# A change to a kernel

A Trainium2 kernel in raw Bass. Each change is traced through the code before it is run; then its result is given, and at the end why.

## The inputs

From the reference program:

~~~python
D_MODEL = 1024
BATCH = 1
SEQ = 512
DEPTH = 2
GRID_W = 64
CTX_LEN = 256
HEAD_DIM = 64
ROPE_BASE = 10000.0
EPS = 1e-6
NEG = -1e30
A_Q_HEADS = D_MODEL // (2 * HEAD_DIM)
A_KV_HEADS = 2
WINDOW = 128
BLOCK = 128
B_DV = 128
B_DK = 64
B_HEADS = D_MODEL // (2 * B_DV)
GATE_RANK = 16
GATE_TAU = 16.0
GLA_CHUNK = 64
C_HEADS = D_MODEL // HEAD_DIM
NA_ROWS = 8
NA_COLS = 16
NA_QCOLS = 16
NA_KCOLS = 32
D_FF = -(-8 * D_MODEL // (3 * 256)) * 256
A_Q = A_Q_HEADS * HEAD_DIM
A_KV = A_KV_HEADS * HEAD_DIM
B_QK = B_HEADS * B_DK
B_V = B_HEADS * B_DV
AB_SIZES = (A_Q, A_KV, A_KV, B_QK, B_QK, B_V, B_V, GATE_RANK, GATE_RANK)
AB_SPLITS = [int(s) for s in np.cumsum(AB_SIZES)[:-1]]
AB_IN = int(sum(AB_SIZES))
AB_OUT = A_Q + B_V
N_EVEN = (DEPTH + 1) // 2
N_ODD = DEPTH // 2
kernel_name = "hybrid_window_gla_natten_dit_block"
_drawn_inputs = setup_inputs
def setup_inputs(seed: int = 0) -> dict:
    key = jax.random.key(seed)
    ks = jax.random.split(key, 24)
    f32 = jnp.float32
    nrm = lambda k, shape, fan_in: jax.random.normal(k, shape, f32) * fan_in ** -0.5
    gain = lambda k, shape: 1.0 + 0.02 * jax.random.normal(k, shape, f32)
    return {
        "x": jax.random.normal(ks[0], (BATCH, SEQ, D_MODEL), f32),
        "c": jax.random.normal(ks[1], (BATCH, D_MODEL), f32),
        "ctx": jax.random.normal(ks[2], (BATCH, CTX_LEN, D_MODEL), f32),
        "c_ctx": jax.random.normal(ks[3], (D_MODEL,), f32),
        "w_mod": 0.5 * nrm(ks[4], (DEPTH, D_MODEL, 6 * D_MODEL), D_MODEL),
        "b_mod": 0.02 * jax.random.normal(ks[5], (DEPTH, 6 * D_MODEL), f32),
        "g_mix_pre": gain(ks[6], (DEPTH, D_MODEL)),
        "g_mix_post": gain(ks[7], (DEPTH, D_MODEL)),
        "g_ffn_pre": gain(ks[8], (DEPTH, D_MODEL)),
        "g_ffn_post": gain(ks[9], (DEPTH, D_MODEL)),
        "w_ffn_in": nrm(ks[10], (DEPTH, D_MODEL, 2 * D_FF), D_MODEL),
        "w_ffn_out": nrm(ks[11], (DEPTH, D_FF, D_MODEL), D_FF),
        "ab_w_in": nrm(ks[12], (N_EVEN, D_MODEL, AB_IN), D_MODEL),
        "ab_w_out": nrm(ks[13], (N_EVEN, AB_OUT, D_MODEL), AB_OUT),
        "a_sink": jax.random.normal(ks[14], (N_EVEN, A_Q_HEADS), f32),
        "gla_gate_f_w": nrm(ks[15], (N_EVEN, GATE_RANK, B_QK), GATE_RANK),
        "gla_gate_f_b": 0.1 * jax.random.normal(ks[16], (N_EVEN, B_QK), f32),
        "gla_gate_b_w": nrm(ks[17], (N_EVEN, GATE_RANK, B_QK), GATE_RANK),
        "gla_gate_b_b": 0.1 * jax.random.normal(ks[18], (N_EVEN, B_QK), f32),
        "gla_norm_g": gain(ks[19], (N_EVEN, B_V)),
        "na_w_in": nrm(ks[20], (N_ODD, D_MODEL, 3 * D_MODEL), D_MODEL),
        "na_w_out": nrm(ks[21], (N_ODD, D_MODEL, D_MODEL), D_MODEL),
        "na_rel_bias": 0.1 * jax.random.normal(ks[22], (N_ODD, C_HEADS, 2 * NA_ROWS - 1, 2 * NA_COLS - 1), f32),
    }
def setup_inputs(seed=0):
    import zlib
    import numpy as np
    out = dict(_drawn_inputs(seed))
    spreads = {}
    factors = {'g_mix_pre': 4.401,
     'g_mix_post': 7.03,
     'g_ffn_pre': 5.18,
     'g_ffn_post': 7.042,
     'a_sink': 64.0,
     'gla_gate_f_b': 5.285,
     'gla_gate_b_b': 6.475,
     'gla_norm_g': 8.0,
     'na_rel_bias': 8.0}
    for name, (base, spread) in spreads.items():
        noise = np.random.default_rng([zlib.crc32(name.encode()), seed]).standard_normal(out[name].shape)
        drawn = base * np.exp(spread * noise) if base else spread * noise
        out[name] = __import__('jax').numpy.asarray(drawn.astype(out[name].dtype))
    for name, factor in factors.items():
        out[name] = (out[name] * factor).astype(out[name].dtype)
    return out
~~~

## The kernel

This version passes the check below. Parts that the changes do not touch are left out, as marked.

~~~python
from contextlib import ExitStack
import numpy as np
import concourse.bass as bass
from concourse import mybir
F32, F32R, BF16 = mybir.dt.float32, mybir.dt.float32r, mybir.dt.bfloat16
ALU, ACT = mybir.AluOpType, mybir.ActivationFunctionType
AX = mybir.AxisListType.X
P = 128
D = 1024
KT = D // P
SEQ, CTX = 512, 256
LT, CT = SEQ // P, CTX // P
# ... lines 13 to 29 left out
RAW, RING = 3, 3
# ... lines 31 to 35 left out
L_TILES, C_TILES = list(range(LT)), list(range(LT, NT))
# ... lines 37 to 65 left out
def weight_units(a):
# ... lines 67 to 74 left out
    def ffn_in(name, l, js):
        begin(name)
        for j in js:
            fm(a["w_ffn_in"][l], [(0, j * P, P)])
            fm(a["w_ffn_in"][l], [(0, DFF + j * P, P)])
# ... lines 80 to 104 left out
    for half in range(2):
# ... lines 106 to 120 left out
    for half in range(2):
# ... lines 122 to 184 left out
def build(nc, a, out):
# ... lines 186 to 193 left out
        return sum(width for layout, _, width, _ in units[u] if layout != "bottom") * {"fm": KT, "four": 4}.get(units[u][0][0], 1)
# ... lines 195 to 204 left out
    with ExitStack() as ctx:
# ... lines 206 to 209 left out
        x_res = sb("x_res", [P, NT, D])
# ... lines 211 to 227 left out
        gate_b = sb("gate_b", [P, 2, D])
# ... lines 229 to 250 left out
        ssq_post, ms_post, rs_post = (sb(n, [P, 24]) for n in ("ssq_post", "ms_post", "rs_post"))
# ... lines 252 to 307 left out
        PS = ctx.enter_context(nc.psum_tensor("ps", [P, 8, 512], F32))
        def ps(bank, lo, hi, p0=0, p1=P):
            return PS[p0:p1].rearrange("p b n -> p (b n)")[:, bank * 512 + lo:bank * 512 + hi]
# ... lines 311 to 323 left out
        (gate_turned, gate_copied, gate_out, gate_in) = map(sem, ("gate_turned", "gate_copied", "gate_out", "gate_in"))
        (ctx_in, x_hi, x_full, x_lo) = map(sem, ("ctx_in", "x_hi", "x_full", "x_lo"))
        (pre_ssq, pre_ms, pre_rs, pre_xs, pre_tr, pre_full, pre_hi, pre_lo) = map(sem, (
            "pre_ssq", "pre_ms", "pre_rs", "pre_xs", "pre_tr", "pre_full", "pre_hi", "pre_lo"))
        (post_y, post_ssq, post_ms, post_rs, post_n, post_x) = map(sem, (
# ... lines 329 to 355 left out
        POST = {"out0L": 0, "out0C": 4, "fo0L": 6, "fo0C": 10, "out1L": 12, "fo1L": 16}
# ... lines 357 to 363 left out
        def wait_tm(eng, name, i, k_units):
            base, tiles = tm_base[name]
            if i == tiles - 1:
                eng.wait_ge(w_used, sp(name) + k_units)
            else:
                eng.wait_ge(tm_done, base + i + 1)
        def slot_free(eng, u):
# ... lines 371 to 374 left out
            if u >= RING:
                eng.wait_ge(w_used, u - RING + 1)
# ... lines 377 to 392 left out
        def gate_load(eng, j):
# ... lines 394 to 396 left out
            if gb_after[j]:
                eng.wait_ge(post_n, gb_after[j])
# ... lines 399 to 401 left out
            eng.dma_start(gate_b[:, 0:n], bass.AP(rows.tensor, rows.offset, [[0, P], [D, n], [1, D]]))\
                .then_inc(gate_in, 16)
# ... lines 404 to 432 left out
        def mod_load(eng, m):
            if m >= MOD_LATE:
                if mod_free(m):
                    eng.wait_ge(mod_acc, sums_done(mod_free(m) - 1))
                if m in (43, 91):
                    eng.wait_ge(pre_lo, PRE["mix1"] if m == 43 else PRE["ffn1L"] + LT)
# ... lines 439 to 462 left out
        def low_part(eng, u):
# ... lines 464 to 466 left out
            eng.tensor_tensor(w_lo[:, u % RING, 0:width], w_raw[:, u % RAW, 0:width],
                              w_hi[:, u % RING, 0:width].bitcast(F32), ALU.subtract).then_inc(low_ready(u)[0], 1)
# ... lines 469 to 498 left out
        gb_need = {"out0L": 1, "out0C": 1, "fo0L": 2, "fo0C": 2, "out1L": 3, "fo1L": 4}
# ... lines 500 to 503 left out
        def post_place(name, i):
            return x_res[:, LT + i % 2, :] if name in ("out1L", "fo1L") else full[:].rearrange("p k n -> p (k n)")
        def post_add(eng, name, i, t):
            eng.wait_ge(post_n, POST[name] + i + 1)
            eng.tensor_tensor(x_res[:, t, :], x_res[:, t, :], post_place(name, i), ALU.add).then_inc(post_x, 1)
# ... lines 509 to 514 left out
        def tm_bank(name, i):
            if name in (("fo0L", 0), ("fo1L", 0)):
                return (4, 6, 2, 0)[i]
            return {"out0L": (4, 6, 0, 2), "out0C": (4, 6), "v1L": (4, 6, 0, 2), "v1C": (4, 6)}.get(
                name, (4, 6, 0, 2) if name[0] in ("fo0L", "fo1L") else (0, 2, 4, 6))[i]
        def free_full(eng, name, i):
            if PRE[name] + i:
                eng.wait_ge(pre_lo, PRE[name] + max(0, i - 1) if name == "ffn1L" else PRE[name] + i)
            n_post = posts_before.get(name, 10 if i < LT else 12)
            if n_post:
                eng.wait_ge(post_x, n_post)
# ... lines 526 to 541 left out
        def _(sync):
# ... lines 543 to 596 left out
            for t in L_TILES[:-1]:
                sync.wait_ge(post_x, POST["fo1L"] + t + 1)
                sync.dma_start(out[0, t * P:(t + 1) * P, :], x_res[:, t, :]).then_inc(stored, 16)
# ... lines 600 to 605 left out
        def _(pool):
# ... lines 607 to 627 left out
            def root(ssq, m, r, width, n_done, s_ssq, s_ms, s_rs, sums=1):
                pool.wait_ge(s_ssq, sums * (n_done + 1))
                pool.tensor_scalar(m, ssq, 1.0 / width, EPS, ALU.mult, ALU.add).then_inc(s_ms, 1)
                pool.wait_ge(s_ms, n_done + 1)
                pool.tensor_tensor(r, m, half_neg[:, 0:m.shape[1]], ALU.pow).then_inc(s_rs, 1)
            def pre(name, i):
                n = PRE[name] + i
                root(ssq_pre[:, n:n + 1], ms_pre[:, n:n + 1], rs_pre[:, n:n + 1], D, n, pre_ssq, pre_ms, pre_rs)
            def post(name, i):
                n = POST[name] + i
                root(ssq_post[:, n:n + 1], ms_post[:, n:n + 1], rs_post[:, n:n + 1], D, n,
                     post_ssq, post_ms, post_rs)
            for i in range(NT):
                pre("mix0", i)
# ... lines 642 to 653 left out
            for i in range(LT):
                post("out0L", i)
                if i:
                    pre("ffn0L", i - 1)
            feed(sp("out0C"))
            pre("ffn0L", LT - 1)
            feed(sp(("fi0L", 0)) + RING - 1)
            for i in range(CT):
                post("out0C", i)
            for i in range(CT):
                pre("ffn0C", i)
            feed(sp("fi0C") + RING - 1)
            for j in range(2 * LT):
                if j == 0 or j % 2 and j < 2 * LT - 1:
                    post("fo0L", (j + 1) // 2)
                feed(sp("fi0C") + 2 * j + RING + 1)
                if j % 2:
                    pre("mix1", j // 2)
            feed(sp("qk1") + 1)
            for i in range(CT):
                post("fo0C", i)
            feed(sp("qk1") + RING - 1)
            for i in range(CT):
                pre("mix1", LT + i)
            feed(sp("out1L") - 1)
# ... lines 679 to 681 left out
            for p, (t, g, f) in enumerate(PAIRS[1]):
                if 4 <= p < 4 + 2 * RING:
                    half_feed(sp("out1L") + p // 2 - 2, p % 2)
                if p == 0:
                    pool.wait_ge(rel_in, 16 * 32)
                for x in range(2):
                    if p:
                        pool.wait_ge(at_r, 2 * (PAIR0[1] + p - 1) + x + 1)
                    at = 0
                    for first, n in near_runs(t):
                        top = BIAS_RUN - 1 - 8 * (first - 2 * t + 2)
                        run = rel[:, g, 7 - (2 * f + x), top:top + 1]
                        run = bass.AP(run.tensor, run.offset, [list(run.ap[0]), [-8, n], [-BIAS_ROW, 8], [-1, 8]])
                        last = pool.tensor_tensor(split(bias_m[:, 4 * P * x + at:4 * P * x + at + CH * n]), run,
                                                  split(near_b[:, t, at:at + CH * n]), ALU.add)
# ... lines 697 to 708 stand in the diff
                post("fo1L", i)
            for i in range(2, LT):
                n, spare = POST["fo1L"] + i, 18 + i
                pool.wait_ge(end_ssq, 2 * (i - 2) + 1)
                pool.tensor_scalar(ms_post[:, spare:spare + 1], ssq_post[:, spare:spare + 1], 1.0, D * EPS, ALU.mult,
                                   ALU.add).then_inc(end_sum, 1)
                pool.wait_ge(end_sum, i - 1)
                pool.wait_ge(end_ssq, 2 * (i - 2) + 2)
                pool.tensor_tensor(ms_post[:, n:n + 1], ms_post[:, spare:spare + 1], ssq_post[:, n:n + 1], ALU.add)\
                    .then_inc(post_ms, 1)
                pool.wait_ge(post_ms, n + 1)
                pool.tensor_tensor(rs_post[:, n:n + 1], ms_post[:, n:n + 1], half_neg[:, 0:1], ALU.pow).then_inc(post_rs, 1)
        @block.scalar
        def _(act):
# ... lines 723 to 729 left out
            def feed(s):
                while fed[0] <= min(s, n_units - 1):
# ... lines 732 to 735 left out
                    act.activation(w_hi[:, u % RING, 0:width], w_raw[:, u % RAW, 0:width],
# ... lines 737 to 746 left out
            def pre_square(name, i, tiles, ready):
                n = PRE[name] + i
                act.wait_ge(*ready)
                square(x_res[:, tiles[i], :], ssq_pre[:, n:n + 1], pre_ssq, n + 1)
            def pre_high(name, i, tiles, whole=True):
                n, t = PRE[name] + i, tiles[i]
                lc, (b, j) = int(t >= LT), PRE_MOD[name]
                act.wait_ge(pre_tr, n + 1)
                free_full(act, name, i)
                act.wait_ge(mod_der, 2 * j + 1)
                act.wait_ge(mod_done, b + 1)
                for k in range(KT // 2):
                    last = act.activation(*turned(name, t, k, n), ACT.Identity, bias=mod_col[:, b, lc, k:k + 1], scale=pre_a[:, j, lc, k:k + 1])
                last.then_inc(pre_half, 1)
                if whole:
                    pre_round(name, i, tiles)
            def pre_round(name, i, tiles):
                n, t = PRE[name] + i, tiles[i]
                act.wait_ge(pre_half, n + 1)
                act.wait_ge(pre_full, n + 1)
                act.activation(tile_of(h_hi, name, t), full_tile(name, t), ACT.Copy).then_inc(pre_hi, 1)
            def post_square(name, i, k_units=None):
                n = POST[name] + i
                if k_units is None:
                    act.wait_ge(post_y, n_y[name] + i + 1)
                    src = y_half[:, i, :]
                else:
                    wait_tm(act, tm_name[name], i, k_units)
                    src = ps(tm_bank(name, i), 0, D)
                square(src, ssq_post[:, n:n + 1], post_ssq, n + 1)
# ... lines 777 to 785 left out
            def ffn_in(name, n_js, width, hooks=None, in_front=None):
                s, f0 = sp(name), FI[name]
                for j in range(n_js):
                    f = f0 + j
                    feed(s + 2 * j + RING - 1)
                    act.wait_ge(w_used, s + 2 * j + 1)
                    if f >= 2:
                        act.wait_ge(ff_full, f - 1)
                    act.activation(silu_g[:, f % 2, 0:width], ps(2 * (f % 2), 0, width), ACT.Silu)\
                        .then_inc(ff_silu, 1)
                    feed(s + 2 * j + RING)
                    if in_front and j in in_front:
                        in_front[j]()
                    act.wait_ge(ff_full, f + 1)
                    act.activation(hid_hi[:, j * width:(j + 1) * width], hid_f[:, f % 2, 0:width], ACT.Copy)\
                        .then_inc(ff_hi, 1)
                    feed(s + 2 * j + RING + 1)
                    if hooks and j in hooks:
                        hooks[j]()
                    for m in late_loads.get((name, j), ()):
                        mod_load(act, m)
            def attention(layer, early, meanwhile):
# ... lines 808 to 856 left out
                for p in range(n_pairs + 3):
# ... lines 858 to 874 left out
                    if layer == 1 and p == n_pairs + 1:
                        act.wait_ge(at_sb, q0 + n_pairs)
                        act.wait_ge(at_o, 2 * (q0 + n_pairs - 4))
                        act.dma_start(x_res[:, 0:LT, :], x_spill.rearrange("t p d -> p t d")).then_inc(x_back, 16)
# ... lines 879 to 884 left out
            act.dma_start(x_res[:, 0:LT, :], a["x"][0].rearrange("(t p) d -> p t d", p=P)).then_inc(x_in, 16)
            act.dma_start(x_res[:, LT:NT, :], a["ctx"][0].rearrange("(t p) d -> p t d", p=P)).then_inc(ctx_in, 16)
# ... lines 887 to 1009 left out
            feed(sp(("fi0L", 1)) + RING - 1)
            ffn_in(("fi0L", 1), FH, SEQ,
                   {1: lambda: mod_copy(7), 3: lambda: mod_copy(8), 5: lambda: gate_store(2), 6: lambda: mod_copy(9),
                    7: lambda: gate_load(act, 1), 10: lambda: mod_copy(10)})
            feed(sp("fi0C") + RING - 1)
            in_front = {max(2 * i - 1, 0): (lambda i=i: post_square("fo0L", i)) for i in range(LT)}
            hooks = {2 * i + 1: (lambda i=i: pre_square("mix1", i, L_TILES, (post_x, POST["fo0L"] + i + 1)))
                      for i in range(LT)}
            hooks |= {10 + 3 * i: (lambda i=i: pre_high("mix1", i, L_TILES)) for i in range(LT)}
            ffn_in("fi0C", FT, CTX, hooks, in_front)
            feed(sp("qk1") + 1)
            for i in range(CT):
                post_square("fo0C", i, FT)
            feed(sp("qk1") + RING - 1)
            for i in range(CT):
                pre_square("mix1", LT + i, range(NT), (post_x, POST["fo0C"] + i + 1))
            for i in range(16):
                s = sp("qk1") + i
                feed(s + RING - 1)
# ... lines 1029 to 1035 left out
                if i < KT:
                    act.activation(c_q[:, i, :], ps(bank, 0, SEQ), ACT.Copy, scale=SCALE).then_inc(fe1_act, 1)
                    if i == 4:
                        for t in C_TILES:
                            pre_high("mix1", t, range(NT))
                    if i == 6:
                        act.wait_ge(pre_xs, PRE["mix1"] + NT)
                        act.wait_ge(pre_ssq, PRE["mix1"] + NT)
                        act.dma_start(x_spill.rearrange("t p d -> p t d"), x_res[:, 0:LT, :]).then_inc(x_out, 16)
# ... lines 1045 to 1047 left out
            def layer1_values(name, tiles, n):
                for i, t in enumerate(tiles):
                    wait_tm(act, name, i, n)
                    act.activation(c_v[:, t, :], ps(tm_bank(name, i), 0, D), ACT.Copy).then_inc(v_act, 1)
# ... lines 1052 to 1062 left out
            for i in range(KT // 2, KT):
                key_high(i, True)
                feed(sp("v1L") + RING + i - KT // 2)
            feed(sp("v1C") - 1)
            layer1_values("v1L", L_TILES, KT)
            act.wait_ge(v_act, NT + LT)
            for i in range(LT - 1):
                act.dma_start(v_shift[0:64, i, :], c_v[64:P, i, :]).then_inc(v_moved, 16)
                act.dma_start(v_shift[64:P, i, :], c_v[0:64, i + 1, :]).then_inc(v_moved, 16)
            act.wait_ge(w_used, sp("v1C"))
            act.wait_ge(post_n, POST["fo0C"] + CT)
            for i in range(KT // 2):
                key_high(i, False)
                query_high(i)
                feed(sp("v1C") + i)
# ... lines 1078 to 1100 stand in the diff
            ffn_in(("fi1L", 1), FH, SEQ)
            feed(sp(("fo1L", 1)) + FH - 1)
            for i in range(2):
                post_square("fo1L", i)
            for i in range(2, LT):
                for h in range(2):
                    at, n = (18, POST["fo1L"])[h] + i, 2 * (i - 2) + h + 1
                    act.wait_ge(end_y, n)
                    square(y_half[:, i, h * D // 2:(h + 1) * D // 2], ssq_post[:, at:at + 1], end_ssq, n)
        @block.vector
        def _(dve):
            def pre_scale(name, i, tiles):
                n = PRE[name] + i
                dve.wait_ge(pre_rs, n + 1)
                if name == "mix1":
                    dve.wait_ge(mod_summed, 7)
                if n >= 2:
                    dve.wait_ge(pre_tr, n - 1)
                dve.tensor_scalar(xs[:, n % 2, :], x_res[:, tiles[i], :], rs_pre[:, n:n + 1], None,
                                  ALU.mult).then_inc(pre_xs, 1)
            def pre_modulate(name, i, tiles):
                n, lc, (b, j) = PRE[name] + i, int(tiles[i] >= LT), PRE_MOD[name]
                dve.wait_ge(pre_tr, n + 1)
                free_full(dve, name, i)
                dve.wait_ge(mod_der, 2 * j + 1)
                dve.wait_ge(mod_done, b + 1)
                for k in range(KT // 2, KT):
                    last = dve.tensor_scalar(*turned(name, tiles[i], k, n), pre_a[:, j, lc, k:k + 1], mod_col[:, b, lc, k:k + 1], ALU.mult, ALU.add)
                last.then_inc(pre_full, 1)
            def pre_low(name, i, tiles):
                n, t = PRE[name] + i, tiles[i]
                dve.wait_ge(pre_hi, n + 1)
                dve.tensor_tensor(tile_of(h_lo, name, t), full_tile(name, t), tile_of(h_hi, name, t).bitcast(F32),
                                  ALU.subtract).then_inc(pre_lo, 1)
            def pre_rest(name, tiles, scaled=0):
                for i in range(scaled, min(2, len(tiles))):
                    pre_scale(name, i, tiles)
                for i in range(len(tiles)):
                    pre_modulate(name, i, tiles)
                    if 2 <= i + 2 < len(tiles):
                        pre_scale(name, i + 2, tiles)
                    pre_low(name, i, tiles)
            def post_norm(name, i, t, k_units=None):
                n, lc = POST[name] + i, int(t >= LT)
                src = ps(tm_bank(name, i), 0, D) if k_units else y_half[:, i, :]
                dve.wait_ge(post_rs, n + 1)
                dve.wait_ge(gate_in, 16 * gb_need[name])
                if n:
                    dve.wait_ge(post_x, n)
                if name in full_free:
                    dve.wait_ge(*full_free[name])
                if name == "fo0L":
                    dve.wait_ge(mod_acc, sums_done(11 * KT - 1))
                dve.scalar_tensor_tensor(post_place(name, i), src, rs_post[:, n:n + 1], gate_b[:, lc, :], ALU.mult,
                                         ALU.mult).then_inc(post_n, 1)
                post_add(dve, name, i, t)
            def take_half(name, k_units):
                for i in range(LT):
                    wait_tm(dve, name, i, k_units)
                    dve.tensor_copy(y_half[:, i, :], ps(tm_bank(name, i), 0, D)).then_inc(half_done, 1)
            def add_half(name, short, i, k_units):
                wait_tm(dve, name, i, k_units)
                dve.wait_ge(half_done, LT * (1 + (short == "fo1L")))
                dve.tensor_tensor(y_half[:, i, :], y_half[:, i, :], ps(tm_bank(name, i), 0, D), ALU.add).then_inc(post_y, 1)
            def modulation(b):
# ... lines 1166 to 1170 left out
                dve.tensor_tensor(mod_col[:, b].rearrange("p v (g j) -> p v g j", j=2), rows,
                                  bias.rearrange("p v (g j) -> p v g j", j=2), ALU.add).then_inc(mod_done, 1)
# ... lines 1173 to 1179 left out
                if i in (1, 4):
                    dve.scalar_tensor_tensor(pre_a[:, 2 * l + which], mod_col[:, b], 1.0, gain, ALU.add,
                                             ALU.mult).then_inc(mod_der, 1)
                else:
                    dve.tensor_tensor(gate_col[:, 2 * l + which], mod_col[:, b], gain, ALU.mult).then_inc(mod_der, 1)
            def add_rows(at):
                free = {2: (pre_lo, NT), 5: (pre_tr, PRE["mix1"]), 6: (post_n, POST["fo0L"]), 7: (mod_summed, 2),
                        8: (mod_summed, 3), 9: (mod_summed, 3), 10: (mod_summed, 4), 11: (pre_tr, PRE["ffn1L"] + LT)}
                for m in late_steps.get(at, ()):
# ... lines 1189 to 1192 left out
                    for lane in range(lanes(b)):
                        acc, c = sum_place(b, lane), c_pad[:, k, lane:lane + 1]
                        if k == 0:
                            dve.tensor_scalar(acc, mod_place(m), c, None, ALU.mult).then_inc(mod_acc, 1)
                        else:
                            dve.wait_ge(mod_acc, sums_done(m - 1) - lanes(b) + lane + 1)
                            dve.scalar_tensor_tensor(acc, mod_place(m), c, acc, ALU.mult, ALU.add).then_inc(mod_acc, 1)
# ... lines 1200 to 1205 left out
            def ffn_in(name, n_js, width, hooks=None):
                s, f0 = sp(name), FI[name]
                for j in range(n_js):
                    f = f0 + j
                    dve.wait_ge(w_used, s + 2 * j + 2)
                    dve.wait_ge(ff_silu, f + 1)
                    if f >= 2:
                        dve.wait_ge(ff_lo, f - 1)
                    dve.tensor_tensor(hid_f[:, f % 2, 0:width], silu_g[:, f % 2, 0:width],
                                      ps(2 * (f % 2) + 1, 0, width), ALU.mult).then_inc(ff_full, 1)
                    dve.wait_ge(ff_hi, f + 1)
                    dve.tensor_tensor(hid_lo[:, j * width:(j + 1) * width], hid_f[:, f % 2, 0:width],
                                      hid_hi[:, j * width:(j + 1) * width].bitcast(F32), ALU.subtract)\
                        .then_inc(ff_lo, 1)
                    if hooks and j in hooks:
                        hooks[j]()
                    add_rows((name, j))
                    if by_dve[s + 1]:
                        feed(s + 2 * j + 2 + RING)
            def attention(layer):
                pairs, q0, c0 = PAIRS[layer], PAIR0[layer], CHUNK0[layer]
                prob = (prob0, prob1)[layer]
                def maximum(p):
# ... lines 1229 to 1247 left out
                    if layer == 0:
                        dve.wait_ge(at_r, 2 * (q0 + p + 1))
                        heads = slice(2 * s, 2 * s + 2)
                        dve.scalar_tensor_tensor(negm[:, c % 2, heads], raw_max[:, s, :], -SCALE,
                                                 nsink[:, f:f + 5:4], ALU.mult, ALU.min).then_inc(at_m, 1)
# ... lines 1253 to 1268 left out
                def inverse(c):
# ... lines 1270 to 1272 left out
                    if layer == 0:
                        dve.wait_ge(at_sink, c + 1)
                        dve.tensor_tensor(sm[:, c % 2, 2, :], den, sm[:, c % 2, 1, :], ALU.add).then_inc(at_den, 1)
# ... lines 1276 to 1278 left out
                def normalize(c):
# ... lines 1280 to 1282 left out
                    dve.tensor_tensor(mixed_out(layer), ps(bank, 0, 2 * P), mixed_out(layer),
                                      ALU.mult).then_inc(at_on, 1)
# ... lines 1285 to 1331 left out
            def modulation_half(h):
# ... lines 1333 to 1344 left out
                dve.scalar_tensor_tensor(pre_a[:, 0, :, cols], mod_col[:, 1, :, cols], 1.0, gain, ALU.add,
                                         ALU.mult).then_inc((mod_half, mod_der)[h], 1)
# ... lines 1347 to 1411 left out
            def gla_state(i):
# ... lines 1413 to 1424 left out
                for d, chunk in enumerate((f_order[i], b_order[i])):
                    dve.tensor_tensor(state[:, i, 2 * d:2 * d + 2], state[:, i, 2 * d:2 * d + 2],
                                      bcast(decay[:, 2 * d:2 * d + 2, chunk], P), ALU.mult).then_inc(gl_s, 1)
            def gla_mask(t):
# ... lines 1429 to 1440 left out
                dve.tensor_tensor(att_m[:, 0], att_m[:, 0], att_m[:, 1], ALU.add).then_inc(gl_msk, 1)
# ... lines 1442 to 1450 left out
            def gla_gate(t):
                dve.wait_ge(gl_f, t + 1)
                cols = slice(t * P, (t + 1) * P)
                dve.tensor_tensor(b_o[:, :, cols], ps(4, 0, 512).rearrange("p (h n) -> p h n", h=4), b_o[:, :, cols],
                                  ALU.mult).then_inc(gl_full, 1)
            def gla_gain(j):
                dve.wait_ge(fe_act, 4 + j + 1)
                dve.tensor_scalar(b_o[:, j], b_o[:, j], par_col[:, 64 + j:65 + j], None, ALU.mult).then_inc(bo_done, 1)
            def rotate(i):
# ... lines 1460 to 1469 left out
                dve.tensor_tensor(rope_t[:, 1], rope_t[:, 1], sin, ALU.mult).then_inc(rope_m, 1)
                dve.wait_ge(rope_m, n + 1)
                dve.tensor_tensor(dst, rope_t[:, 0], rope_t[:, 1], ALU.add).then_inc(rope_done, 1)
# ... lines 1473 to 1515 left out
            for i in range(LT):
                post_norm("out0L", i, i, KT)
                if 1 <= i < LT - 1:
                    pre_scale("ffn0L", i - 1, L_TILES)
            pre_rest("ffn0L", L_TILES, scaled=2)
            for i in range(CT):
                post_norm("out0C", i, LT + i, KT - KEPT)
            for i in range(CT):
                pre_scale("ffn0C", i, C_TILES)
            ffn_in(("fi0L", 0), FH, SEQ, {1: lambda: pre_rest("ffn0C", C_TILES, scaled=2),
# ... lines 1526 to 1529 left out
            ffn_in(("fi0L", 1), FH, SEQ, {0: lambda: modulation(6), 2: lambda: modulation(7), 4: lambda: modulation(8),
# ... lines 1531 to 1535 left out
            feed(sp("fi0C") + RING)
            mix1 = range(NT)
            hooks = {2 * i: (lambda i=i: post_norm("fo0L", i, i)) for i in range(LT)}
            hooks |= {5: lambda: pre_scale("mix1", 0, mix1), 7: lambda: pre_scale("mix1", 1, mix1),
                      3: lambda: modulation(10)}
            for i in range(LT):
                hooks[10 + 3 * i] = lambda i=i: pre_modulate("mix1", i, mix1)
                hooks[11 + 3 * i] = lambda i=i: (pre_scale("mix1", i + 2, mix1) if i + 2 < LT else None,
                                                 pre_low("mix1", i, mix1))
            ffn_in("fi0C", FT, CTX, hooks)
            feed(sp("fo0C") + FT - 1)
            for i in range(CT):
                post_norm("fo0C", i, LT + i, FT)
            for i in range(LT, NT):
                pre_scale("mix1", i, mix1)
            for i in range(LT, NT):
                pre_modulate("mix1", i, mix1)
                pre_low("mix1", i, mix1)
# ... lines 1554 to 1562 left out
                dve.wait_ge(qk_hi, q_split(i))
                dve.tensor_tensor(two(q_lo[:, i, :]), two(c_q[:, i, :]), q_high(i).bitcast(F32),
                                  ALU.subtract).then_inc(qk_lo, 1)
            for i in range(KT // 2, KT):
                key_low(i, True)
            for i in range(KT // 2):
                key_low(i, False)
                query_low(i)
                feed(sp("v1C") + i)
            feed(sp("out1L") - 1)
# ... lines 1573 to 1592 stand in the diff
            ffn_in(("fi1L", 1), FH, SEQ)
            feed(sp(("fo1L", 1)) + FH - 1)
            def cols(h):
                return slice(h * D // 2, (h + 1) * D // 2)
            def end_add(i, h):
                if h == 0:
                    dve.wait_ge(end_half, i - 1)
                    dve.wait_ge(half_done, 2 * LT)
                else:
                    wait_tm(dve, ("fo1L", 1), i, FH)
                dve.tensor_tensor(y_half[:, i, cols(h)], y_half[:, i, cols(h)], ps(tm_bank(("fo1L", 1), i) + h, 0, D // 2),
                                  ALU.add).then_inc(end_y, 1)
            def end_gate(i, part, times, done):
                n = POST["fo1L"] + i
                dve.wait_ge(gate_in, 16 * gb_need["fo1L"])
                dve.wait_ge(post_x, n if i < 2 else n - 1)
# ... lines 1609 to 1612 left out
                dve.scalar_tensor_tensor(post_place("fo1L", i)[:, part], y_half[:, i, part], times, gate_b[:, 0, part],
                                         ALU.mult, ALU.mult).then_inc(done, 1)
            def end_out(i, part, ready, done):
                n = POST["fo1L"] + i
                dve.wait_ge(post_rs, n + 1)
                dve.wait_ge(*ready)
                dve.scalar_tensor_tensor(x_res[:, i, part], post_place("fo1L", i)[:, part], rs_post[:, n:n + 1],
                                         x_res[:, i, part], ALU.mult, ALU.add).then_inc(done, 1)
            whole, root_d = slice(0, D), float(D) ** 0.5
            add_half(("fo1L", 1), "fo1L", 0, FH)
            end_gate(0, whole, 1.0, post_n)
            end_out(0, whole, (post_n, POST["fo1L"] + 1), post_x)
            add_half(("fo1L", 1), "fo1L", 1, FH)
            end_gate(1, whole, 1.0, post_n)
            end_add(2, 0)
            end_out(1, whole, (post_n, POST["fo1L"] + 2), post_x)
            end_add(2, 1)
            end_gate(2, whole, root_d, post_n)
            end_add(3, 0)
            end_out(2, whole, (post_n, POST["fo1L"] + 3), post_x)
# ... lines 1633 to 1638 left out
        def _(pe):
            readers = {}
            def claim(*banks):
                for b in banks:
                    for s, v in readers.pop(b, ()):
                        pe.wait_ge(s, v)
            def read_by(banks, *who):
                for b in banks:
                    readers[b] = who
# ... lines 1648 to 1655 left out
            def fm_unit(s, outs, done=True, middle=None):
                split_ready(s)
                w = {"hi": w_hi[:, s % RING], "lo": w_lo[:, s % RING]}
# ... lines 1659 to 1741 left out
            def claim_tile(name):
                return lambda i: claim(tm_bank(name, i), tm_bank(name, i) + 1)
            def two_halves(name):
                return lambda i: [(ps(tm_bank(name, i) + n, 0, 512), 512 * n, 512) for n in range(2)]
            def modulation_rows(todo):
                for m in todo:
                    b, k = divmod(m, KT)
                    bank = mod_bank(b)
                    if k == 0:
                        claim(bank)
# ... lines 1752 to 1757 left out
                    if k == KT - 1:
                        read_by((bank,), (mod_copied, b + 1))
            def modulation_sum(b):
                bank = mod_bank(b)
                claim(bank)
# ... lines 1763 to 1770 left out
                read_by((bank,), (mod_copied, b + 1))
            def modulation_columns(b):
                bank = column_bank(b)
                claim(bank)
# ... lines 1775 to 1778 left out
                read_by((bank,), (mod_done, b + 1))
            def pre_turn(name, tiles):
                for i in tiles:
                    n = PRE[name] + i
                    b = pre_bank(name, n)
                    claim(b, b + 1)
                    pe.wait_ge(pre_xs, n + 1)
                    for k in range(KT):
                        mm = pe.transpose(ps(b, k * P, (k + 1) * P), xs[:, n % 2, k * P:(k + 1) * P], ident[:])
                    mm.then_inc(pre_tr, 1)
                    read_by((b, b + 1), (pre_full, n + 1), (pre_half, n + 1))
            def gate_turn(j):
                bank = GATE_BANK[j]
                claim(bank)
                pe.wait_ge(mod_der, 2 * j + 2)
# ... lines 1794 to 1800 stand in the diff
                    if j == 0 and halves:
                        for half in range(2):
                            pe.wait_ge(pre_lo, PRE[halves] + (half + 1) * LT // 2)
                            for up in range(2):
                                bank = 2 * (f % 2) + up
                                if half == 0:
                                    claim(bank)
# ... lines 1808 to 1813 stand in the diff
                        claim(bank)
                        fm_unit(s + 2 * j + up, [(ps(bank, 0, width), col0, width)])
                        read_by((bank,), (ff_full, f + 1) if up else (ff_silu, f + 1))
                    if hooks and j in hooks:
                        hooks[j]()
            def ffn_out(name, fi, n_units, tiles, width, base, tail=0, halves=()):
                f0 = FI[fi]
                hid = {"hi": hid_hi, "lo": hid_lo}
                tm_product(name, n_units,
                           lambda x, k, t: hid[x][:, k * width + (t - base) * P:k * width + (t - base + 1) * P],
                           tiles, two_halves(name), ready=lambda k: pe.wait_ge(ff_lo, f0 + k + 1), before=claim_tile(name),
                           tail=tail, halves=halves)
            def attention(layer, early, start):
# ... lines 1827 to 1852 left out
                def scores(p):
# ... lines 1854 to 1856 left out
                    claim(*banks[0], *banks[1])
# ... lines 1858 to 1872 left out
                    for x in range(2):
                        read_by(banks[x], (at_r, 2 * (q0 + p) + x + 1))
# ... lines 1875 to 1952 left out
            def keep_busy(bank, n):
                for _ in range(n):
                    pe.matmul(ps(bank, 0, 256), ident[:], x_res[:, 0, 0:256], start=True, stop=True, skip_group_check=True)
# ... lines 1956 to 2086 left out
            for i in range(13):
                bl = 2 * (i % 2)
                claim(bl, bl + 1)
                fm_unit(sp("in0") + i, [(ps(bl, 0, SEQ), 0, SEQ), (ps(bl + 1, 0, CTX), SEQ, CTX)],
                        middle=lambda: in0_step(i, 0))
                read_by((bl, bl + 1), (fe_act, i + 1), *([(fe_dve, i - 7)] if i >= 8 else []))
                in0_step(i, 1)
            gate_turn(0)
            claim(7)
            keep_busy(7, 6)
# ... lines 2097 to 2099 left out
            tm_product("out0L", KT, h_act, L_TILES, two_halves("out0L"), before=claim_tile("out0L"), tail=KEPT,
                       first_order=(2, 3, 0, 1))
            pe.wait_ge(at_lo, CHUNK0[1])
            for i in range(LT):
                b = tm_bank("out0L", i)
                read_by((b, b + 1), (post_n, POST["out0L"] + i + 1))
            tm_product("out0C", KT - KEPT, h_act, C_TILES, two_halves("out0C"), before=lambda i: claim(4 + 2 * i, 5 + 2 * i),
                       after=lambda k: pre_turn("ffn0L", [OUT0_TURNS[k]]) if k in OUT0_TURNS else None, kept="out0L")
            for i in range(CT):
                read_by((4 + 2 * i, 5 + 2 * i), (post_n, POST["out0C"] + i + 1))
            ffn_in(("fi0L", 0), FH, 0, SEQ, {1: lambda: pre_turn("ffn0C", range(CT)),
                                             7: lambda: modulation_sum(5), 8: lambda: modulation_columns(5),
                                             9: lambda: gate_turn(1), 10: lambda: modulation_sum(6)},
                   "ffn0L")
            ffn_out(("fo0L", 0), ("fi0L", 0), FH, L_TILES, SEQ, 0, tail=2)
            for i in range(LT):
                b = tm_bank(("fo0L", 0), i)
                read_by((b, b + 1), (half_done, i + 1))
            ffn_in(("fi0L", 1), FH, 0, SEQ, {0: lambda: modulation_columns(6), 1: lambda: modulation_sum(7),
                                             2: lambda: modulation_columns(7), 3: lambda: modulation_sum(8),
                                             4: lambda: modulation_columns(8), 5: lambda: gate_turn(2),
                                             6: lambda: modulation_sum(9), 7: lambda: modulation_columns(9),
                                             10: lambda: modulation_sum(10)})
            ffn_out(("fo0L", 1), ("fi0L", 1), FH, L_TILES, SEQ, 0, tail=2)
            for i in range(LT):
                b = tm_bank(("fo0L", 1), i)
                read_by((b, b + 1), (post_y, i + 1))
            hooks = {2: lambda: modulation_columns(10)}
            hooks |= {9 + 3 * i: (lambda i=i: pre_turn("mix1", [i])) for i in range(LT)}
            ffn_in("fi0C", FT, SEQ, CTX, hooks)
            ffn_out("fo0C", "fi0C", FT, C_TILES, CTX, LT)
            for i in range(CT):
                read_by((2 * i, 2 * i + 1), (post_n, POST["fo0C"] + i + 1))
            pe.wait_ge(pre_lo, PRE["mix1"] + LT)
            for i in range(16):
                bank = qk_bank(i)
                if i < KT:
                    claim(bank)
                    outs = [(ps(bank, 0, SEQ), 0, SEQ)]
                else:
                    claim(bank, bank + 1)
# ... lines 2141 to 2143 left out
                read_by((bank,) if i < KT else (bank, bank + 1), (fe1_act, i + 1))
                if i == 3:
                    pre_turn("mix1", C_TILES)
            tm_product("v1L", KT, h_act, L_TILES, two_halves("v1L"), before=claim_tile("v1L"))
            for i in range(LT):
                b = tm_bank("v1L", i)
                read_by((b, b + 1), (v_act, NT + i + 1))
            pe.wait_ge(fe1_act, 16)
            def context_values(scores):
                tm_product("v1C", KT - KEPT, h_act, C_TILES, two_halves("v1C"), before=claim_tile("v1C"),
                           after=lambda k: scores(k - 4) if 4 <= k < 6 else None, tail=2, kept="v1L")
# ... lines 2155 to 2176 stand in the diff
                read_by((b, b + 1), (half_done, LT + i + 1))
            ffn_in(("fi1L", 1), FH, 0, SEQ)
            ffn_out(("fo1L", 1), ("fi1L", 1), FH, L_TILES, SEQ, 0, tail=RING, halves=(2, 3))
INPUTS = ["x", "c", "ctx", "c_ctx", "w_mod", "b_mod", "g_mix_pre", "g_mix_post", "g_ffn_pre", "g_ffn_post", "w_ffn_in",
          "w_ffn_out", "ab_w_in", "ab_w_out", "a_sink", "gla_gate_f_w", "gla_gate_f_b", "gla_gate_b_w",
          "gla_gate_b_b", "gla_norm_g", "na_w_in", "na_w_out"]
def kernel(**inputs):
    import concourse.bacc as bacc
    from concourse.bass_utils import run_bass_kernel_spmd
# ... lines 2186 to 2191 left out
    out = nc.dram_tensor("out_y", (1, SEQ, D), F32, kind="ExternalOutput").ap()
# ... lines 2193 to 2195 left out
~~~

## The check

Each version is built for the chip and then run in the instruction-level simulator with its race detector on. The run must end, and the outputs must be finite and agree with the reference within bounds. A version can fail by a data race, a semaphore race, a deadlock, NaN or inf, wrong values, a read of memory that it has not written, or a refusal by the build. The simulator fills memory that was never written with NaN and refuses most reads of bytes that still belong to an earlier tile. The race detector takes semaphore waits and drains, with what follows from them, as order. Queue order serves between TensorE's matmuls and transposes, except in the row-tile case below; on another engine it does not order a compute instruction's write after an earlier compute instruction's read, whatever the distance. It also counts as data races, when nothing orders them, two engines on one PSUM bank and 32-partition quadrant, reads included; two matmuls from different row tiles of one tiling mode into one bank and quadrant; and two Pool instructions in which different Q7 cores both read or both write the same 16 partitions, the cores being counted from each operand's start partition. A wait on an engine's compute instruction covers its earlier compute instructions. Most reads of SBUF or PSUM bytes last written under another tensor's name are refused, padding included.

## Change 1, to the kernel above

~~~diff
--- before.py
+++ after.py
@@ -697,12 +697,15 @@
                         at += CH * n
                     last.then_inc(at_b, 1)
             feed(sp("out1L") + 7)
-            for i in range(LT):
-                post("out1L", i)
-                if i:
-                    pre("ffn1L", i - 1)
+            post("out1L", 0)
+            pre("ffn1L", 0)
+            post("out1L", 1)
+            post("out1L", 2)
+            pre("ffn1L", 1)
             feed(sp(("fi1L", 0)))
-            pre("ffn1L", LT - 1)
+            post("out1L", 3)
+            pre("ffn1L", 2)
+            pre("ffn1L", 3)
             feed(sp(("fi1L", 0)) + 1)
             feed(sp(("fo1L", 1)) + FH - 1)
             for i in range(2):
@@ -1078,23 +1081,23 @@
             feed(sp("out1L") - 1)
             attention(1, 2, lambda: layer1_values("v1C", C_TILES, KT - KEPT))
             feed(sp("out1L") + 7)
-            for i in range(3):
-                post_square("out1L", i, KT)
-                if i:
-                    pre_square("ffn1L", i - 1, L_TILES, (post_x, POST["out1L"] + i))
+            def square_sum(i):
+                pre_square("ffn1L", i, L_TILES, (post_x, POST["out1L"] + i + 1))
+            post_square("out1L", 0, KT)
+            square_sum(0)
+            post_square("out1L", 1, KT)
+            post_square("out1L", 2, KT)
+            square_sum(1)
             pre_high("ffn1L", 0, L_TILES, whole=False)
             feed(sp(("fi1L", 0)))
             post_square("out1L", 3, KT)
-            pre_square("ffn1L", 2, L_TILES, (post_x, POST["out1L"] + 3))
+            square_sum(2)
             pre_round("ffn1L", 0, L_TILES)
-            pre_high("ffn1L", 1, L_TILES, whole=False)
-            pre_square("ffn1L", 3, L_TILES, (post_x, POST["out1L"] + 4))
-            pre_round("ffn1L", 1, L_TILES)
+            pre_high("ffn1L", 1, L_TILES)
+            square_sum(3)
             feed(sp(("fi1L", 0)) + 1)
-            pre_high("ffn1L", 2, L_TILES, whole=False)
-            pre_high("ffn1L", 3, L_TILES, whole=False)
-            pre_round("ffn1L", 2, L_TILES)
-            pre_round("ffn1L", 3, L_TILES)
+            pre_high("ffn1L", 2, L_TILES)
+            pre_high("ffn1L", 3, L_TILES)
             ffn_in(("fi1L", 0), FH, SEQ, {6: lambda: mod_copy(11), 8: lambda: gate_store(3),
                                           10: lambda: gate_load(act, 3)})
             feed(sp(("fi1L", 1)) + RING - 1)
@@ -1573,20 +1576,39 @@
             attention(1)
             feed(sp("out1L") + KT - 1)
             dve.wait_ge(x_back, 16)
-            for i in range(3):
-                post_norm("out1L", i, i, KT)
-                if i:
-                    pre_scale("ffn1L", i - 1, L_TILES)
+            def gated(i):
+                dve.wait_ge(post_ssq, POST["out1L"] + i + 1)
+                if i == 0:
+                    dve.wait_ge(gate_in, 16 * gb_need["out1L"])
+                if i >= 2:
+                    dve.wait_ge(post_x, POST["out1L"] + i - 1)
+                dve.tensor_tensor(post_place("out1L", i), ps(tm_bank("out1L", i), 0, D), gate_b[:, 0, :],
+                                  ALU.mult).then_inc(post_n, 1)
+            def joined(i):
+                n = POST["out1L"] + i
+                dve.wait_ge(post_n, n + 1)
+                dve.wait_ge(post_rs, n + 1)
+                dve.scalar_tensor_tensor(x_res[:, i, :], post_place("out1L", i), rs_post[:, n:n + 1], x_res[:, i, :],
+                                         ALU.mult, ALU.add).then_inc(post_x, 1)
+            gated(0)
+            joined(0)
+            gated(1)
+            pre_scale("ffn1L", 0, L_TILES)
+            joined(1)
+            gated(2)
             pre_modulate("ffn1L", 0, L_TILES)
-            post_norm("out1L", 3, 3, KT)
+            joined(2)
+            pre_scale("ffn1L", 1, L_TILES)
+            gated(3)
+            pre_modulate("ffn1L", 1, L_TILES)
+            pre_low("ffn1L", 0, L_TILES)
             pre_scale("ffn1L", 2, L_TILES)
-            pre_low("ffn1L", 0, L_TILES)
-            pre_modulate("ffn1L", 1, L_TILES)
-            pre_scale("ffn1L", 3, L_TILES)
+            joined(3)
             pre_low("ffn1L", 1, L_TILES)
             pre_modulate("ffn1L", 2, L_TILES)
+            pre_scale("ffn1L", 3, L_TILES)
+            pre_low("ffn1L", 2, L_TILES)
             pre_modulate("ffn1L", 3, L_TILES)
-            pre_low("ffn1L", 2, L_TILES)
             pre_low("ffn1L", 3, L_TILES)
             ffn_in(("fi1L", 0), FH, SEQ, {7: lambda: modulation(11)})
             take_half(("fo1L", 0), FH)
@@ -1794,7 +1816,7 @@
                 pe.matmul(ps(bank, 0, P, 0, 2 * KT), gate_col[:, j].rearrange("p v k -> p (v k)"), ident[:],
                           start=True, stop=True).then_inc(gate_turned, 1)
                 read_by((bank,), (gate_copied, j + 1))
-            def ffn_in(name, n_js, col0, width, hooks=None, halves=None):
+            def ffn_in(name, n_js, col0, width, hooks=None, halves=None, inside=None):
                 s, f0 = sp(name), FI[name]
                 for j in range(n_js):
                     f = f0 + j
@@ -1808,6 +1830,8 @@
                                 at, n = half * width // 2, width // 2
                                 fm_unit(s + up, [(ps(bank, at, at + n), col0 + at, n)], half == 1)
                                 read_by((bank,), (ff_full, f + 1) if up else (ff_silu, f + 1))
+                                if inside and (half, up) == (0, 0):
+                                    inside()
                         continue
                     for up in range(2):
                         bank = 2 * (f % 2) + up
@@ -2155,22 +2179,26 @@
                 for i in range(CT):
                     read_by((4 + 2 * i, 5 + 2 * i), (v_act, NT + LT + i + 1))
             attention(1, 2, context_values)
+            def out1_read(i):
+                read_by((2 * i, 2 * i + 1), (post_n, POST["out1L"] + i + 1))
+            def norm_turn(i):
+                claim(2 * i, 2 * i + 1)
+                pre_turn("ffn1L", [i])
             def out1_between(i, k):
-                if (i, k) == (LT - 1, KT - RING):
-                    read_by((0, 1), (post_n, POST["out1L"] + 1))
-                    pre_turn("ffn1L", [0])
+                if (i, k) == (LT - 2, KT - 1):
+                    out1_read(0)
+                    norm_turn(0)
             tm_product("out1L", KT, h_act, L_TILES, two_halves("out1L"), tail=RING, before=claim_tile("out1L"),
                        ready=lambda k: pe.wait_ge(at_lo, CHUNK0[1] + 8 * (k // 4) + 7 + k % 4 // 2),
                        between=out1_between)
             for i in range(1, LT):
-                read_by((2 * i, 2 * i + 1), (post_n, POST["out1L"] + i + 1))
-            for i in range(1, LT):
-                claim(2 * i, 2 * i + 1)
-                if i < LT - 1:
-                    keep_busy(2 * i, 5)
-                pre_turn("ffn1L", [i])
+                out1_read(i)
+            norm_turn(1)
+            claim(4, 5)
+            keep_busy(4, 5)
+            norm_turn(2)
             ffn_in(("fi1L", 0), FH, 0, SEQ, {6: lambda: modulation_sum(11), 7: lambda: modulation_columns(11),
-                                             8: lambda: gate_turn(3)}, "ffn1L")
+                                             8: lambda: gate_turn(3)}, "ffn1L", lambda: norm_turn(3))
             ffn_out(("fo1L", 0), ("fi1L", 0), FH, L_TILES, SEQ, 0, tail=2)
             for i in range(LT):
                 b = tm_bank(("fo1L", 0), i)
~~~

### Trace

1. Hunks in order.
 - Pool: order becomes post 0, pre 0, post 1, post 2, pre 1, feed, post 3, pre 2, pre 3 (`post_ms`, `post_rs`, `pre_ms`, `pre_rs`).
 - ACT: squares, highs and rounds of out1L/ffn1L are reordered.
 - DVE: `post_norm` is replaced by `gated` (PSUM times `gate_b` into `x_res[:, LT + i % 2]`, `post_n`) and `joined` (times rs plus residual, `post_x`). Scale, modulate and low are reordered.
 - PE `ffn_in`: new `inside` hook after half 0, up 0.
 - PE out1L: turn 0 moves from (3, 5) to (2, 7), `keep_busy` stays only on bank 4, and turn 3 goes inside `ffn_in`.

2. Numbers. `POST["out1L"]` is 12, so tile i makes `post_ssq`, `post_n`, `post_rs` and `post_x` reach 13+i. PRE of ffn1L is written Q; six mix0, four ffn0L, two ffn0C and six mix1 tiles suggest 18. `tm_bank("out1L", i)` falls to the default, 0, 2, 4, 6. D_FF is 2816, so FT=22 and FH=11.

3. Does the PE block for ever at turn 0? `norm_turn(0)` claims banks 0,1, so it needs `post_n` 13, and it needs `pre_xs` Q+1. DVE before that runs gated(0), joined(0), gated(1), pre_scale(0). gated(1) waits `post_ssq` 14, which needs `tm_done` for tile 1; tile 1 ends before tile 2's last unit. joined(0) needs `post_rs` 13, from Pool `post("out1L", 0)`. pre_scale(0) needs `pre_rs` Q+1, from Pool pre 0, from ACT `square_sum(0)`, which waits `post_x` 13. None needs tile 2. The body of `tm_product` is left out, so whether the hook comes before or after the matmuls of (2, 7) is not visible; either position works by this chain.

4. Middle trips. ACT post_square(2) waits tile 2. `square_sum(1)` waits `post_x` 14, from joined(1), which follows pre_scale(0) and needs `post_rs` 14 from Pool post 1, already ahead of Pool's wait on tile 2. gated(2) needs `post_ssq` 15, issued by ACT before `square_sum(1)`. Pre_modulate(0) needs `pre_tr` Q+1. joined(2) needs Pool post 2, placed before pre 1. pre_scale(1) needs pre 1, hence `square_sum(1)`. All precede.

5. Tile 3. ACT `feed(sp(("fi1L", 0)))` needs `w_used` of sp+6, so tile 3's unit 5; the PE reaches it after turn 0. Pool feeds the same unit after pre 1 and holds nothing the PE needs there. gated(3) needs `post_ssq` 16, and ACT's post_square(3) depends on PE matmuls only. pre_modulate(1) needs turn 1, which needs `post_n` 14 and `pre_xs` Q+2, both earlier in DVE order.

6. Last trips. pre_low(0) needs `pre_hi` Q+1: ACT's `square_sum(2)` (`post_x` 15, joined(2) done), then pre_round(0) with `pre_full` Q+1. pre_scale(2) needs Pool pre 2, after post 3, which has `post_ssq` 16. joined(3) follows. `square_sum(3)` comes after pre_high(1) whole, which needs `pre_full` Q+2, given before pre_low(0). pre_low(1) has `pre_hi` Q+2. pre_modulate(2) needs turn 2: `post_n` 15 and `pre_xs` Q+3 exist. pre_scale(3) needs Pool pre 3, from `square_sum(3)`. pre_low(2) needs ACT's second weight feed, `w_used` of sp+7, then high 2 and round 2.

7. Turn 3 inside `ffn_in`. Half 0 waits `pre_lo` Q+2, reached by pre_low(1) with no use of turn 3. It writes bank 0 (f = 44 if the groups count 11, 11, 22) and then `inside()` claims 6,7 (`post_n` 16) and waits `pre_xs` Q+4. DVE gives that before its pre_low(2). Unit s needs its hi and lo parts; their feeds stand before post 3 and post_square(3). Half 1 waits Q+4, after turn 3. The hook fires only for half 0, up 0, so exactly once. No cycle.

8. Does the interrupted bank 0 suffer? The turn writes the tile-3 pair; `pre_bank` is left out, but the old `claim(2 * i, 2 * i + 1)` before each turn agrees with 6,7. The Trainium skill's PSUM page says the first matmul flag clears bits only in its own bank, so bank 0 keeps its state.

9. PSUM collisions. ACT squares read banks 2i, 2i+1 and DVE gated(i) reads them after `post_ssq` 13+i, so the two do not overlap. The PE writes only after `post_n`, which therefore covers both readers. keep_busy on bank 4 follows `claim(4, 5)`, and norm_turn(2)'s empty claim is harmless, since the wait was made already.

10. keep_busy also reads `x_res[:, 0, 0:256]`, which joined(0) writes. `post_n` 15 comes from gated(2), which waited `post_x` 13. That orders the write before the read.

11. Waits of `post_norm`: `post_x` n, `full_free` if it holds out1L, gate and rs; the gate wait is now in gated(0) and the rs wait in `joined`. gated(0) and gated(1) have no `post_x` wait. Their target `x_res[:, 4]` or `[:, 5]` was written by the fo0C adds and then by ACT's `v_shift` DMAs, which the PE waits for and reads in attention; ACT waited `post_x` 12 for mix1, and the out1L matmuls it waits for come after those reads, so its later `post_ssq` covers both. DVE's mix1 scale reads are covered by the `pre_tr` waits. gated(2) reuses slot 4 after joined(0) (`post_x` 13), gated(3) slot 5 after joined(1) (`post_x` 14). `gate_in` is waited once on the same queue, and its next load goes by `post_n`, still incremented by the reader. `full_free` guards the `full` place, by its name; its contents are left out.

12. Same-engine reads after writes: joined(i) waits `post_n` 13+i for the product; pre_scale(i) reads the `x_res` tile after `pre_rs`, which descends from `post_x`. joined's in-place operand comes from the DMA covered by `x_back`.

13. `full` slots: `free_full` asks `pre_lo` Q, Q, Q+1, Q+2, which implies two slots. pre_modulate(1) ahead of pre_low(0) is allowed; modulate 2 has low 0, modulate 3 has low 1. `posts_before` is hidden; DVE now has `post_x` 14 at modulate 0 against 15 before, and the earlier posts using `full` end at 12. `h_hi` tile 0, read by out1L, is written by pre_round(0) after post_square(3), hence after all units.

14. xs: scale 2 waits `pre_tr` Q+1, scale 3 Q+2. Counters rise in tile order on every engine. `tensor_tensor` with one PSUM and one SBUF input is legal: the skill's PSUM page allows one PSUM input. The algebra is (y·g)·rs + x, as before up to rounding.

15. Weighing: no cycle or unordered pair appears. The riskiest new access is gated(i) reusing `x_res[:, LT + i % 2, :]`, closed by `dve.wait_ge(post_x, POST["out1L"] + i - 1)`. What remains open is the hidden call of `between` at k = 7 and `posts_before`. A pass is expected.

Verdict before the run: it passes the check (chance of passing: 84 in 100).

### Result

The version passed the check. It also gave the right result on a Trainium2 chip.

## Why change 1 passed

A near version failed with a data race:

~~~text
PsumBankConflict: PSUM bank conflict (core 0): DVE READ(ps) and the earlier Activation READ(ps) both use PSUM bank 0, partitions 0-31, and nothing orders them: the earlier instruction is Activation instruction #939 and engine DVE is only synchronized with Activation instructions through #938.
Prior Instruction I-4131 : ACT Activation wait:S[pre_ssq]>=18 out=[dt.bfloat16@junk_set:[[1024, 128], [1, 1024]], dt.float32@ssq_post_set+12:[[24, 128], [1, 1]]] in=[dt.float32@ps_set:[[4096, 128], [1, 1024]], 0, 1, 0] func=ActivationFunctionType.Square  update:S[post_ssq]++1
[cut]
~~~

From that version to this one:

~~~diff
--- before.py
+++ after.py
@@ -1578,5 +1578,5 @@
             dve.wait_ge(x_back, 16)
             def gated(i):
-                wait_tm(dve, "out1L", i, KT)
+                dve.wait_ge(post_ssq, POST["out1L"] + i + 1)
                 if i == 0:
                     dve.wait_ge(gate_in, 16 * gb_need["out1L"])
@@ -2181,5 +2181,5 @@
             attention(1, 2, context_values)
             def out1_read(i):
-                read_by((2 * i, 2 * i + 1), (post_n, POST["out1L"] + i + 1), (post_ssq, POST["out1L"] + i + 1))
+                read_by((2 * i, 2 * i + 1), (post_n, POST["out1L"] + i + 1))
             def norm_turn(i):
                 claim(2 * i, 2 * i + 1)
~~~

The easiest place to break is a PSUM bank pair read by two engines. ACT squares out1L tile i out of banks 2i and 2i+1 (`post_square("out1L", i, KT)`), and DVE's new `gated(i)` reads the same pair.

The kernel before was protected by `dve.wait_ge(post_rs, n + 1)` in `post_norm`, since Pool makes `post_rs` only after `post_ssq`. Change 1 moves that wait into `joined`. The line that keeps `gated` right is `dve.wait_ge(post_ssq, POST["out1L"] + i + 1)`: 13 for tile 0.

The near version waited only for the matmuls (`wait_tm`). Its message names bank 0, DVE READ against Activation instruction #939, the Square into `ssq_post_set+12`, which is tile 0, with DVE synchronized only through #938. The checker counts read against read, and the Trainium skill's PSUM page reports that pairing as a real `PSUM_COLLISION`.

The same wait lets `out1_read` name `post_n` alone: `gated` increments it after waiting for the square, so the PE's claim covers both readers.

The trace in hindsight. The forecast was right. Step 9 decided it: squares and `gated(i)` share banks, the `post_ssq` wait of 13+i separates them, and `post_n` then covers both readers. Step 15 names the reuse of `x_res[:, LT + i % 2, :]` as riskiest; the near run failed at the bank pair of step 9 instead. Steps 3, 8, 11 and 13 leaned on left-out lines (`tm_product`, `pre_bank`, `full_free`, `posts_before`), and step 7 on a conditional count, f = 44. The message's wait for `pre_ssq` 18 agrees with the Q = 18 of step 2. The pass shows that the hidden call of `between` and the value in `posts_before` do no harm here.

To carry over. When a DVE read of PSUM is moved ahead of a wait that followed from another engine's read of the same bank, check that some other wait from which that read's completion follows replaces it, as the `post_ssq` wait does here, and that a release naming only one reader still implies the other.
